# A change to a kernel

A Trainium2 kernel in raw Bass. Each change is traced through the code before it is run; then its result is given, and at the end why.

## The inputs

From the reference program:

~~~python
D_MODEL = 1024
BATCH = 1
SEQ = 256
DEPTH = 2
HEAD_DIM = 64
NSA_HEADS = 4
DIFF_HEADS = 4
FOX_HEADS = 8
NSA_WIDTH = NSA_HEADS * HEAD_DIM
DIFF_WIDTH = DIFF_HEADS * HEAD_DIM
FOX_WIDTH = FOX_HEADS * HEAD_DIM
MIX_WIDTH = NSA_WIDTH + DIFF_WIDTH + FOX_WIDTH
NSA_KV_HEADS = 1
NSA_GROUP = NSA_HEADS // NSA_KV_HEADS
NSA_BRANCHES = 3
CMP_BLOCK = 32
CMP_STRIDE = 16
CMP_HIDDEN = 256
SLC_BLOCK = 64
SLC_TOPK = 16
WINDOW = 512
DIFF_QK_DIM = HEAD_DIM // 2
DIFF_V_DIM = HEAD_DIM
D_FF = 2752
PLE_DIM = 256
ROPE_THETA = 10000.0
QUERY_BLOCK = 128
SLC_QUERY_BLOCK = 32
LN_EPS = 1e-5
NEG_BIG = -1e30
DEEPNORM_ALPHA = (2.0 * DEPTH) ** 0.25
DEEPNORM_BETA = (8.0 * DEPTH) ** -0.25
IN_SPLITS = (
    NSA_WIDTH,
    6 * NSA_KV_HEADS * HEAD_DIM,
    NSA_BRANCHES * NSA_HEADS,
    2 * DIFF_HEADS * DIFF_QK_DIM,
    2 * DIFF_HEADS * DIFF_QK_DIM,
    DIFF_HEADS * DIFF_V_DIM,
    FOX_WIDTH, FOX_WIDTH, FOX_WIDTH,
    FOX_HEADS,
)
IN_COLS = sum(IN_SPLITS)
N_MOD = 9
def setup_inputs(seed=0):
    out = dict(first_inputs(seed))
    for name, value in second_inputs(seed + 1).items():
        if name != "x":
            out[name + "_2"] = value
    return out
def setup_inputs(seed=0):
    import zlib
    import numpy as np
    out = dict(_drawn_inputs(seed))
    spreads = {}
    factors = {'fox_b_f': 51.448,
     'nsa_pos_k': 200.0,
     'nsa_pos_v': 200.0,
     'nsa_phi_k1': 28.798,
     'nsa_phi_k2': 28.361,
     'diff_lambda': 5.678,
     'diff_subln_g': 176.418,
     'ple_b_gate': 22.853,
     'conv_pw1_b_2': 8.0,
     'conv_dw_b_2': 6.09,
     'conv_ln_g_2': 3.005,
     'conv_ln_b_2': 8.0,
     'conv_pw2_b_2': 5.129,
     'attn_sink_2': 8.0,
     'nsa_phi_v1': 3.256,
     'nsa_phi_v2': 2.95}
    for name, (base, spread) in spreads.items():
        noise = np.random.default_rng([zlib.crc32(name.encode()), seed]).standard_normal(out[name].shape)
        drawn = base * np.exp(spread * noise) if base else spread * noise
        out[name] = __import__('jax').numpy.asarray(drawn.astype(out[name].dtype))
    for name, factor in factors.items():
        out[name] = (out[name] * factor).astype(out[name].dtype)
    return out
~~~

## The kernel

This version passes the check below. Parts that the changes do not touch are left out, as marked.

~~~python
import math
from contextlib import ExitStack
import numpy as np
import concourse.bass as bass
from concourse import mybir
P = 128
D = 1024
KT = D // P
S = 256
ST = S // P
DEPTH = 2
FF = 2816
FT = FF // P
Q = 512
RING = 11
STEPS = 11
LOOPS = FT // STEPS
AHEAD = 8
GROUPS = 18
NEG = -1e30
ALPHA = (2.0 * DEPTH) ** 0.25
CMP_BLOCK, CMP_STRIDE = 32, 16
NC = (S - CMP_BLOCK) // CMP_STRIDE + 1
HID = 256
# ... lines 25 to 30 stand in the diff
F32 = mybir.dt.float32
F32R = mybir.dt.float32r
ALU = mybir.AluOpType
ACT = mybir.ActivationFunctionType
AX = mybir.AxisListType
(T_CMP, T_KSLC, T_KWIN, T_FORGET, T_NQ, T_DQ, T_DK, T_FQ, T_FK) = (0, 1, 2, 3, 4, 6, 8, 10, 14)
PROJ_SCALE = [1.0, 1.0, 64 ** -0.5, 32 ** -0.5, 1.0, 64 ** -0.5, 64 ** -0.5, 1.0, 1.0]
V_SLC, V_WIN, V_DIFF, V_FOX, V_ALL = 0, 64, 128, 384, 896
def columns():
    widths = [("ident", P), ("swap64", P), ("swap32", P), ("swapax", P), ("mean", P), ("row_sel", 2), ("low", P), ("high", P),
              ("nsa_cos", S), ("nsa_sin", S), ("diff_cos", S), ("diff_sin", S), ("ax_cos", S), ("ax_sin", S),
              ("cmp_add", ST * NC), ("cmp_mul", ST * NC), ("kc_cos", NC), ("kc_sin", NC),
# ... lines 43 to 53 left out
def lay_constants(inp):
    place, width = columns()
    c = np.zeros((P, width), np.float32)
    def put(name, a, rows=slice(0, P)):
        s, w = place[name]
        c[rows, s:s + w] = a
# ... lines 60 to 86 left out
    seen = (ends[None, None, :] <= np.arange(S).reshape(ST, P).T[:, :, None])
# ... lines 88 to 117 left out
def stream():
    def ffn(key):
        for t in range(FT):
            if t % STEPS == 0:
                yield ("up", key, t, 8, False)
            elif t % STEPS > 1:
# ... lines 124 to 128 left out
    fills = [("ada", l, g, 8, True) for l in range(DEPTH) for g in range(GROUPS)][::-1]
    for l in range(DEPTH):
        yield from ffn(("ffn1", l))
        yield fills.pop()
# ... lines 133 to 140 left out
        yield fills.pop()
        yield from (("rows", ("w_out", l), t, 2, False) for t in range(KT - 2))
        yield ("rows", ("w_out", l), KT - 2, 4, False)
        yield fills.pop()
        yield from ffn(("ffn2", l))
        yield fills.pop()
# ... lines 147 to 150 left out
        if l == DEPTH - 1:
            yield fills.pop()
    for l in range(DEPTH):
        yield fills.pop()
        yield from ffn(("ffn1_2", l))
        yield fills.pop()
        if l == 0:
            for t in range(KT):
                for a in range(2):
                    yield ("up_half", ("conv", 0), (t, a), 2, False)
                    yield fills.pop()
            yield fills.pop()
            yield fills.pop()
            yield ("tile", ("pw2", 0), 0, 4, False)
            yield from (("tile", ("pw2", 0), t, 2, False) for t in range(2, KT))
            yield fills.pop()
        else:
# ... lines 168 to 170 left out
            for _ in range(LATE_FILLS):
                yield fills.pop()
            yield fills.pop()
            yield from tiles(("wo", 0), KT)
        yield from ffn(("ffn2_2", l))
    assert not fills
def raw_quarters():
    return [raw for _, _, _, n, raw in stream() for _ in range(n)]
def lay_weights(inp):
# ... lines 180 to 226 left out
    items = list(stream())
# ... lines 228 to 235 left out
    for kind, key, t, n, _ in items:
# ... lines 237 to 239 left out
        elif kind == "up_half":
# ... lines 241 to 243 left out
        elif kind in ("down", "rows"):
            w = once(kind, key, lambda: by_k(down(key) if kind == "down" else matrix(key)))
            parts = [w[:, i, a * Q:a * Q + Q] for a in range(2) for i in range(t, t + n // 2)]
        elif kind == "tile":
            w = once("tile", key, lambda: by_k(matrix(key)))
            parts = [w[:, 4 * a:4 * a + 4, i * P:i * P + P].reshape(P, -1) for a in range(2) for i in range(t, t + n // 2)]
        elif kind == "values":
            parts = [once("values", key, lambda: by_k(matrix(key)))[:, :, 2 * t * P:2 * t * P + 2 * P].reshape(P, -1)]
        elif kind == "ada":
            parts = [once("ada", key, lambda: by_k(inp["ada_w_2"][key]))[:, :, t * Q:t * Q + Q].reshape(P, -1)]
        elif kind == "phi":
            parts = [np.concatenate([inp[m][key].reshape(CMP_BLOCK, 64, HID).transpose(1, 0, 2)
                                     for m in ("nsa_phi_k1", "nsa_phi_v1")], axis=0).reshape(P, -1)[:, t * n * Q:(t + 1) * n * Q]]
        elif kind == "phi2":
            k2, v2 = by_k(inp["nsa_phi_k2"][key]), by_k(inp["nsa_phi_v2"][key])
            parts = [np.concatenate([k2, k2], axis=2).reshape(P, -1), np.zeros((P, Q - 2 * P), np.float32), v2.reshape(P, -1)]
        elif kind == "ple_p":
# ... lines 261 to 280 left out
    def __call__(self, sem, n=1):
# ... lines 282 to 285 left out
def build(nc, weights, consts, norms, x_in, tokens_in, ctx_in, out, n_quarters):
# ... lines 287 to 289 left out
    with ExitStack() as stack:
        def sb(name, shape, dt=F32):
            return stack.enter_context(nc.sbuf_tensor(name, shape, dt))
        def sem(name):
            return stack.enter_context(nc.semaphore(name))
        ps = stack.enter_context(nc.psum_tensor("ps", [P, 8, 512], F32))
# ... lines 296 to 309 left out
        mods = sb("mods", [P, NMOD, KT, 2])
# ... lines 311 to 358 left out
        square = hidden
# ... lines 360 to 367 left out
        def c(name, rows=slice(0, P)):
            s, w = place[name]
            return cst[rows, s:s + w]
# ... lines 371 to 384 left out
        normed_by_act = sem("normed_by_act")
        normed_by_dve = sem("normed_by_dve")
        x_turned = sem("x_turned")
        quarter_done = sem("quarter_done")
        high_ready = sem("high_ready")
        low_ready = sem("low_ready")
        silu_ready = sem("silu_ready")
        hidden_ready = sem("hidden_ready")
        h_high = sem("h_high")
        h_low = sem("h_low")
        z_ready = sem("z_ready")
        stat_ready = sem("stat_ready")
# ... lines 397 to 402 stand in the diff
        scaled_ready = sem("scaled_ready")
        norm_ready = sem("norm_ready")
        shifted = sem("shifted")
        in_ready = sem("in_ready")
        sig_ready = sem("sig_ready")
        res_ready = sem("res_ready")
        dve_step = sem("dve_step")
        act_step = sem("act_step")
        stored = sem("stored")
        result_ready = sem("result_ready")
        proj_ready = sem("proj_ready")
# ... lines 414 to 467 left out
        rows_turned = sem("rows_turned")
        cols_taken = sem("cols_taken")
# ... lines 470 to 499 left out
        def fills_before(l, n):
            return GROUPS * l + 6 * n + (4 if (n, l) != (2, 1) else 6)
        def has_fill(n, l):
            return (n, l) != (2, 1)
# ... lines 504 to 522 left out
        def pieces(T):
            return [(k, h, cols) for k in range(KT) for h, cols in enumerate(halves(T))]
# ... lines 525 to 560 left out
        def _(sp):
            def load(n, source):
                sp.dma_start(raw[:, n, :], source).then_inc(landed[n], 16)
            def slot_free(q, lap=None):
                before = q - RING
                if RAW[before]:
                    sp.wait_ge(quarter_done, before + 1 + RING)
                else:
                    n = sum(not a for a in RAW[:before + 1])
# ... lines 570 to 591 left out
        class PE:
            def __init__(self, pe):
# ... lines 594 to 596 left out
                self.fills = 0
                self.turns = 0
# ... lines 599 to 619 left out
            def quarter(self, lap=None):
                q, lo = self.q, self.split + 1
                assert not RAW[q]
# ... lines 623 to 626 left out
            def raw_quarter(self):
                q = self.q
                assert RAW[q]
# ... lines 630 to 634 left out
            def group(self, outs, T, lap=None, coming=None, halves=(0, 1)):
                for a in halves:
                    quarters = []
                    for i in range(4):
                        k = 4 * a + i
                        for n, (o, first) in enumerate(outs):
# ... lines 641 to 655 left out
            def ffn(self, T, rms=False):
# ... lines 657 to 687 left out
                        self.done(m)
                for _ in range(2):
                    pe.wait_ge(h_low, self.seen(h_low))
                for a in range(2):
                    two = [self.quarter(), self.quarter()]
                    for i in range(4):
                        d = 4 * a + i
                        for n, (h, lo) in enumerate(two):
                            w = (h[:, i * P:i * P + P], lo[:, i * P:i * P + P])
                            hs = split_at(FT - 2 + n, T)
                            m = self.mm3(y_tile(T, d), w, hs, False, n == 1, skip_group_check=True)
                            if i == 3:
# ... lines 700 to 706 stand in the diff
                    h, lo = lhs(f)
                    return self.mm3(ps[:, 4 + 2 * t + a, :], (h[:, rows], lo[:, rows]), w, first, last, skip_group_check=True)
                for f in range(n - 2):
                    ready(f)
                    for a in range(2):
                        w = self.quarter()
                        for t in range(ST):
                            m = product(t, a, f, w, f == 0, False)
                        self.done(m)
                ready(n - 2)
                ready(n - 1)
                w = [[self.quarter() for _ in range(2)] for _ in range(2)]
# ... lines 719 to 731 left out
            def power(self, T, bank, k):
                n = T // 4
                for j in range(4):
                    m = self.mm(ps[32 * j:32 * j + 32, bank, 0:n], c("mean")[:, 0:32], square[:, k, j * n:j * n + n], k == 0, k == KT - 1,
                                skip_group_check=True)
                if k == KT - 1:
                    m.then_inc(stat_ready, 1)
            def power_of(self, T, k):
                self.pe.wait_ge(sq_ready, self.seen(sq_ready))
                self.power(T, 0, k)
            def spread(self, T, bank):
                n = T // 4
                self.pe.wait_ge(recip_ready, self.seen(recip_ready))
                for part in range(2):
                    for half in range(2):
                        rows = slice(32 * (2 * half + part), 32 * (2 * half + part) + 32)
                        self.mm(ps[:, bank + half, part * n:part * n + n], c("mean", rows), std[rows, 0:n], True, True).then_inc(rstd_ready, 1)
# ... lines 749 to 757 stand in the diff
                if self.turns:
                    self.pe.wait_ge(cols_taken, self.turns)
                self.turns += 1
                self.pe.wait_ge(rows_taken, self.turns)
                for i in range(4):
                    m = self.mm(ps[:, bank, 2 * i:2 * i + 2], row_buf[:, i * P:i * P + P], c("row_sel"), True, True)
                m.then_inc(rows_turned, 1)
# ... lines 765 to 778 stand in the diff
                    self.mm(ps[:, bank, :], r(ident_r[:]), r(low_r[:].unsqueeze(1).broadcast_to([P, 4, P])), True, True, skip_group_check=True)
            def fills_out(self):
                if self.fills:
                    self.pe.wait_ge(rows_taken, self.fills)
                if self.turns:
                    self.pe.wait_ge(cols_taken, self.turns)
            def post_norm(self, scale, eps, g, b):
                pe, seen = self.pe, self.seen
                def turn(t, k):
                    at = k % 2 * S + t * P
                    return nc.tensor.transpose(ps[:, 4 + k // 2, at:at + P], tokens_block(t, k), c("ident"))
                self.fill(2, 3)
                pe.wait_ge(z_ready, seen(z_ready, 4))
                pe.wait_ge(normed_by_act, seen(normed_by_act))
                for k in range(KT):
                    turn(0, k)
                pe.wait_ge(normed_by_dve, seen(normed_by_dve))
                for k in range(KT):
                    if k == 4:
                        pe.wait_ge(normed_by_act, seen(normed_by_act))
                    m = turn(1, k)
                    if k % 2 == 1:
# ... lines 801 to 818 stand in the diff
                self.group([(ps[:, d, 0:S], True) for d in range(4)], S, coming=coming)
                w = [self.raw_quarter() for _ in range(4)]
                p = self.raw_quarter()
                for k in range(2):
                    for a in range(2):
                        for i in range(4):
                            d = 4 * a + i
                            m = self.mm(y_tile(S, d), w[2 * k + a][:, i * P:i * P + P], p[:, k * S:k * S + S], k == 0 and d % 2 == 0, k == 1,
                                        skip_group_check=True)
                        m.then_inc(quarter_done, 2 if k and a else 1)
                for d in range(4, KT):
                    self.pe.wait_ge(sig_ready, self.seen.now(sig_ready) + d - 3)
# ... lines 831 to 835 left out
            def mixer(self, l):
# ... lines 837 to 945 left out
                def scores(first):
# ... lines 947 to 953 left out
                    for m in range(2):
                        for n, (a, b) in enumerate(((high_at, high_at), (low_at, high_at), (high_at, low_at))):
                            for j in pair:
                                qt, kt, p0, wd, _, _ = JOBS[j][1][m]
                                rows = slice(p0, p0 + wd)
                                self.mm(ps[:, score_bank(j), m * S:m * S + kw], r(a(qt)[rows, 0, own]), r(b(kt)[rows, 0, 0:kw]),
                                        m == 0 and n == 0, False, skip_group_check=True)
                    for j in pair:
                        for m in range(2):
                            p0, wd, _, fh = JOBS[j][1][m][2:]
                            rows = slice(p0, p0 + wd)
                            if fh is not None:
                                self.mm(ps[:, score_bank(j), m * S:m * S + kw], r(pick_r[rows, fh:fh + 1].broadcast_to([64, P])), r(forget_r[rows, 0:kw]),
# ... lines 967 to 971 left out
                def blocks(j):
                    t, maps, _, _ = JOBS[j]
                    return [(m, kb, m * S + kb * P, v) for m, (_, _, _, _, v, _) in enumerate(maps) for kb in range(t + 1)]
                self.jobs(len(JOBS), 2, scores, blocks, lambda j, kb, v: val[:, kb, v:v + 64], lambda j: JOBS[j][0] + 1)
                pe.wait_ge(out_taken, seen.now(out_taken))
                self.stream(10)
# ... lines 978 to 981 left out
            def values(self, o, rows):
                for a in range(4):
                    h, lo = self.quarter()
                    for t in rows:
                        for i in range(2):
                            k = 2 * a + i
                            at = 256 * (t - rows[0])
# ... lines 989 to 991 left out
            def jobs(self, n, maps, scores, blocks, v_of, kbs):
                pe, seen = self.pe, self.seen
                e0, p0, o0 = seen.now(exp_done), seen.now(probs_t_ready), seen.now(out_taken)
                for j in range(n + 3):
# ... lines 996 to 999 left out
                    if 2 <= j <= n + 1:
# ... lines 1001 to 1004 left out
                        for i, (m, kb, at, v) in enumerate(blocks(a)):
                            o = nc.tensor.transpose(ps[:, 3 + a % 2, i * P:i * P + P], probs[:, a % 3, at:at + P], c("ident"))
                        o.then_inc(turned, 1)
                    if j >= 3:
# ... lines 1009 to 1012 left out
                        for i, (m, kb, at, v) in enumerate(blocks(a)):
                            o = self.mm(ps[:, 5 + a % 2, m * P:m * P + P], probs_t[:, a % 2, i * P:i * P + P],
                                        v_of(a, kb, v).unsqueeze(1).broadcast_to([P, 2, 64]), kb == 0, kb == kbs(a) - 1)
                        o.then_inc(out_ready, 1)
                seen(exp_done, maps * n), seen(probs_t_ready, n), seen(out_taken, n)
            def turn_heads(self):
                pe, seen = self.pe, self.seen
                pe.wait_ge(heads_whole, seen(heads_whole))
                for t in range(ST):
                    for b in range(2):
                        for i in range(4):
                            o = nc.tensor.transpose(ps[:, 2 * t + b, i * P:i * P + P], heads[:, t, (4 * b + i) * P:(4 * b + i) * P + P], c("ident"))
                        o.then_inc(heads_turned, 1)
                pe.wait_ge(in_ready, seen(in_ready, 4))
# ... lines 1027 to 1033 stand in the diff
                pe, seen = self.pe, self.seen
                coming = self.coming_input(512)
                for n in range(KT):
                    if n >= 2:
                        pe.wait_ge(conv_taken, seen.now(conv_taken) + n - 1)
                    for a in range(2):
                        self.group([(ps[:, 2 * (n % 2) + g, :], True) for g in range(2)], 512, coming=coming if n == 0 else None, halves=(a,))
                        self.fill(6, 7)
                seen(conv_taken, KT)
                self.fill(6, 7)
                self.fill(6, 7)
                for k in range(KT):
                    self.stat(512, 0, z_ready, conv_out, k)
                self.stream(12, 2)
                for k in range(KT):
                    if k % 2 == 0:
                        pe.wait_ge(sq_ready, seen(sq_ready))
                    self.power(512, 1, k)
                self.stream(6, 2)
                self.spread(512, 4)
                self.stream(14, 2)
                coming = self.coming_input(S)
                self.fills_out()
# ... lines 1057 to 1063 stand in the diff
                seen(in_ready, 2 * KT)
                self.group([(ps[:, 0, 0:S], True), (ps[:, 0, S:512], False)], S, coming=[i0 + 2 * k + 1 for k in range(KT)])
                pe.wait_ge(in_ready, seen.now(in_ready))
                for n in range(2, 10):
                    o = ps[:, n // 2, n % 2 * S:n % 2 * S + S] if n < 8 else ps[:, 4 + n % 2, :]
                    self.tile(o, S if n < 8 else 512)
                self.fills_out()
                for a in range(4):
                    h, lo = self.quarter()
                    for t in range(4):
                        for i in range(2):
                            k = 2 * a + i
# ... lines 1076 to 1089 left out
                def scores(first):
                    pair = (first, first + 1)
                    for n, (a, b) in enumerate(((zh, zh), (zl, zh), (zh, zl))):
                        for j in pair:
                            t, p, g, i = JOBS2[j]
                            rows = slice(64 * i, 64 * i + 64)
                            at = S * (4 * p + g) + t * P
                            self.mm(ps[:, score_bank(j), :], r(flat(a)[rows, at:at + P]), r(flat(b)[rows, 2048 + 512 * p:2048 + 512 * p + 512]),
                                    n == 0, False, skip_group_check=True)
                    for j in pair:
                        t = JOBS2[j][0]
                        self.mm(ps[:, score_bank(j), P:2 * P] if t == 0 else ps[:, score_bank(j), 0:P], r(ident_r[:]), r((low_r if t == 0 else high_r)[:]),
                                False, True, skip_group_check=True).then_inc(score_ready, 1)
                def v_of(j, kb, v):
                    t, p, g, i = JOBS2[j]
                    return v_at[:, kb, 64 * (2 * p + i):64 * (2 * p + i) + 64]
                self.jobs(len(JOBS2), 1, scores, lambda j: [(0, kb, kb * P, None) for kb in range(4)], v_of, lambda j: 4)
                self.fill(7, 4)
                self.turn_heads()
# ... lines 1109 to 1116 stand in the diff
            stages(PE(pe))
        class Act:
            def __init__(self, act):
                self.act, self.seen = act, Seen()
                self.by_tile = False
                self.q = 0
                self.s = 0
                self.n = 0
                self.fills = 0
                self.taken = 0
            def f(self, out, in_, func, **kw):
                return nc.scalar.activation(out, in_, func, **kw)
# ... lines 1129 to 1141 left out
            def ahead(self, n=0):
                while self.s < self.q + n + AHEAD:
                    self.high()
# ... lines 1145 to 1168 left out
            def ffn(self, T, rms=False):
# ... lines 1170 to 1172 left out
                self.take_rows()
# ... lines 1174 to 1195 left out
            def take_rows(self):
                if self.taken == self.fills:
                    return
                self.act.wait_ge(quarter_done, self.rows_at + RING)
                if self.taken:
                    self.act.wait_ge(rows_turned, self.taken)
                self.taken += 1
                self.f(row_buf[:], ps[:, self.rows_bank, :], ACT.Copy).then_inc(rows_taken, 1)
            def fill(self, rows=4, cols=6):
                self.take_rows()
                self.q += KT
                self.rows_at, self.rows_bank = self.q, rows
                self.fills += 1
            def root_first(self):
                self.f(spare[:], c("eps")[:, 0:1], ACT.Sqrt)
            def roots_of(self, T, bank):
                self.f(std[:, 0:T // 4], ps[:, bank, 0:T // 4], ACT.Sqrt, bias=c("eps")[:, 4:5], scale=1.0 / D).then_inc(std_ready, 1)
            def scaled(self, T, func, bias, splits):
# ... lines 1214 to 1219 stand in the diff
            def post_norm(self, scale, eps, g, b):
                act, seen = self.act, self.seen
                self.root_first()
                self.fill(2, 3)
                for t in range(ST):
                    act.wait_ge(moments_ready, seen(moments_ready))
                    self.f(root[:, t:t + 1], mean_var[:, t, 1:2], ACT.Sqrt, bias=c("eps")[:, eps:eps + 1]).then_inc(std_ready, 1)
                    act.wait_ge(unit_ready, seen(unit_ready))
                    own = tokens(t) if t == 0 else tokens(t, 2, 2)
                    self.f(own, own, ACT.Identity, bias=unit[:, t, 1:2], scale=unit[:, t, 0:1]).then_inc(normed_by_act, 1)
                for k in range(KT):
                    act.wait_ge(shifted, seen(shifted))
                    self.f(r(zh[:, k, 0:S]), x[:, k, 0:S], ACT.Copy).then_inc(norm_ready, 1)
                    if k < 2:
                        self.ahead(2 * k - 6)
                    if k == 2:
                        self.take_rows()
                    if k in (3, 5, 7):
                        self.ahead(k // 2 - 4)
                seen(in_ready, KT)
            def pre_norm(self, T, n, l):
                act, seen = self.act, self.seen
# ... lines 1242 to 1247 stand in the diff
                    if (n, l) != (0, 0) or k % 2 == 0:
                        act.wait_ge(res_ready, seen(res_ready, T // S if (n, l) != (0, 0) else 1))
                    self.f(square[:, k, 0:T], x[:, k, 0:T], ACT.Square).then_inc(sq_ready, 1)
                if self.by_tile:
                    self.q += 2 * KT
                    self.by_tile = False
                if has_fill(n, l):
                    self.fill(6, 7)
                elif self.taken < fills_before(l, n):
                    self.take_rows()
                self.ahead(-7 if T == 512 else -5)
# ... lines 1259 to 1269 stand in the diff
                self.take_rows()
                for d in range(KT):
                    if d < 4:
                        self.act.wait_ge(quarter_done, self.q + 5 + d + RING)
                        if d == 3:
                            self.q += 13
                            self.ahead(2)
                    else:
                        self.used(2)
                    self.f(square[:, d, 0:S], ps[:, d % 4, d // 4 * S:d // 4 * S + S], ACT.Sigmoid,
                           bias=c(f"ple_b{l}")[:, d:d + 1]).then_inc(sig_ready, 1)
                if l == DEPTH - 1:
                    self.fill()
            def mixer(self, l):
                act, seen = self.act, self.seen
                self.ahead(4)
                self.take_rows()
# ... lines 1287 to 1354 left out
                self.take_rows()
# ... lines 1356 to 1392 left out
            def conv(self):
# ... lines 1394 to 1407 left out
                for n in range(1, KT):
                    act.wait_ge(conv_taken, seen.now(conv_taken) + n + 1)
                    for t in range(SIDES[n]):
# ... lines 1411 to 1415 left out
                        if n == KT - 1:
                            if t in (2, 7):
                                self.fill(6, 7)
                            if t == 11:
                                self.take_rows()
# ... lines 1421 to 1426 left out
                        if t == 5:
                            self.take_rows()
# ... lines 1429 to 1438 left out
                for k in range(0, KT, 2):
                    act.wait_ge(dev_ready, seen(dev_ready))
                    self.f(square[:, k:k + 2, :], conv_out[:, k:k + 2, :], ACT.Square).then_inc(sq_ready, 1)
# ... lines 1442 to 1450 left out
            def attention(self):
# ... lines 1452 to 1472 left out
                self.take_rows()
# ... lines 1474 to 1481 left out
                self.take_rows()
                self.turn_heads()
                self.by_tile = True
            def finish(self):
                act, seen = self.act, self.seen
                self.root_first()
                for k in range(KT):
                    act.wait_ge(res_ready, seen(res_ready))
                    self.f(square[:, k, 0:S], x[:, k, 0:S], ACT.Square).then_inc(sq_ready, 1)
# ... lines 1491 to 1495 left out
        class Dve:
            def __init__(self, dve):
# ... lines 1498 to 1503 left out
                self.fills = 0
                self.taken = 0
# ... lines 1506 to 1526 left out
            def ahead(self, n=0):
                while self.s < self.q + n + AHEAD:
                    self.low()
# ... lines 1530 to 1577 left out
            def y_wait(self, T, d):
                if self.by_tile and self.paired and d < 2:
                    self.used(1 if d else 3)
                elif self.by_tile:
                    self.used(2 if T == 512 else 4)
                elif d % 4 == 3:
# ... lines 1584 to 1586 left out
            def take_cols(self, bank):
                if self.taken == self.fills:
                    return
                g = self.taken % GROUPS
                self.taken += 1
                self.dve.wait_ge(rows_turned, self.taken)
                nc.vector.tensor_copy(mods_raw[:].rearrange("p a k c -> p (a k c)")[:, 8 * g:8 * g + 8], ps[:, bank, 0:8]).then_inc(cols_taken, 1)
                if g % 2 == 1:
                    self.dve.wait_ge(cols_taken, self.taken)
                    self.modulation((self.taken - 1) // GROUPS, g // 2)
            def fill(self, rows=4, cols=6):
                self.take_cols(cols)
                self.q += KT
                self.fills += 1
            def filled(self):
                self.q += KT
                self.fills += 1
            def modulation(self, l, at):
                b = c(f"ada_b{l}")[:, at * KT:at * KT + KT].unsqueeze(2).broadcast_to([P, KT, 2])
                i = self.tt(mods[:, at], mods_raw[:, at], b, ALU.add)
                if at % 3 == 1:
                    self.link(i)
                    gn = c(f"norm_g{l}")[:, at // 3 * KT:at // 3 * KT + KT].unsqueeze(2).broadcast_to([P, KT, 2])
                    i = self.stt(mod_a[:, at // 3], mods[:, at], 1.0, gn, ALU.add, ALU.mult)
                elif at in (2, 8):
                    self.link(i)
                    i = self.ts(mods[:, at], mods[:, at], 0.5, None, ALU.mult)
                i.then_inc(mods_ready, 1)
            def tokens_wait(self):
                if self.norms == 0:
                    self.dve.wait_ge(tokens_landed, 16)
                elif self.norms % 3 == 0:
# ... lines 1619 to 1621 left out
            def post_norm(self, scale, eps, g, b):
                v, seen = self.dve, self.seen
                end = self.q + RING
                pending = self.taken < self.fills
# ... lines 1626 to 1628 left out
                def moments_of(t, a):
# ... lines 1630 to 1635 left out
                    self.stt(z, z, scale, y, ALU.mult, ALU.add).then_inc(z_ready, 1)
# ... lines 1637 to 1653 left out
                for m in range(KT + 1):
                    if m < KT:
                        if m % 2 == 0:
                            v.wait_ge(x_turned, seen(x_turned))
                        self.ts(x[:, m, 0:S], turned_x(m), g[:, m:m + 1], b[:, m:m + 1], ALU.mult, ALU.add).then_inc(shifted, 1)
                    if m >= 1:
# ... lines 1660 to 1665 left out
                        if k == 2 and pending:
                            self.take_cols(3)
                        if k in (3, 5, 7):
                            self.ahead(k // 2 - 4)
                self.ahead()
            def recip_of(self, T):
                self.dve.wait_ge(std_ready, self.seen(std_ready))
                nc.vector.reciprocal(std[:, 0:T // 4], std[:, 0:T // 4]).then_inc(recip_ready, 1)
            def pre_norm(self, T, n, l):
                v, seen = self.dve, self.seen
                if (n, l) == (0, 0):
                    v.wait_ge(ctx_landed, 16)
# ... lines 1678 to 1688 stand in the diff
                rstd = ps[:, 4:6, 0:T // 2]
                items = pieces(T)
                per = T // S
                for m in range(len(items) + 1):
                    if m < len(items):
                        k, h, cols = items[m]
                        if T == 512:
                            self.stt(wide[:, k, cols], x[:, k, cols], mod_a[:, n, k, h:h + 1], rstd[:, h], ALU.mult, ALU.mult).then_inc(scaled_ready, 1)
                        else:
                            self.stt(in_halves(wide[:, k, cols]), in_halves(x[:, k, cols]), mod_a[:, n, k, h:h + 1], rstd, ALU.mult, ALU.mult).then_inc(scaled_ready, 1)
                    if m >= 1:
                        k, h, cols = items[m - 1]
# ... lines 1701 to 1707 stand in the diff
                    self.take_cols(7)
                self.ahead()
            def ple(self, l):
                v, seen = self.dve, self.seen
                self.ahead()
                projected = self.q + 13 + RING
                for n in range(4):
                    self.ahead(4)
                    self.q += 9 if n == 1 else 4
                    v.wait_ge(sig_ready, seen(sig_ready, 2))
                    if n == 0:
                        v.wait_ge(quarter_done, projected)
                    self.link(self.tt(square[:, 2 * n:2 * n + 2, 0:S], square[:, 2 * n:2 * n + 2, 0:S], y_bank(n), ALU.mult))
                    self.tt(x[:, 2 * n:2 * n + 2, 0:S], x[:, 2 * n:2 * n + 2, 0:S], square[:, 2 * n:2 * n + 2, 0:S], ALU.add).then_inc(res_ready, 1)
# ... lines 1722 to 1724 left out
            def rotate(self, x2, bank, name):
# ... lines 1726 to 1731 left out
                self.tt(x2, x2, t, ALU.add).then_inc(rope_ready, 1)
                v.wait_ge(rope_ready, seen(rope_ready))
            def mixer(self, l):
# ... lines 1735 to 1739 left out
                nc.vector.tensor_reduce(lam_s[:, 0:2], lam_t[:].rearrange("p (a b) -> p a b", a=2), AX.X, ALU.add).then_inc(lam_in, 1)
# ... lines 1741 to 1755 left out
                for half in range(2):
                    rows = slice(64 * half, 64 * half + 64)
                    a = raw[rows, :]
                    window = bass.AP(a.tensor, a.offset, [list(a.ap[0]), [1, CMP_BLOCK], [CMP_STRIDE, NC]])
                    pos = c(f"pos{l}", rows).unsqueeze(2).broadcast_to([64, CMP_BLOCK, NC])
                    self.tt(block_kv[rows, :, NC * half:NC * half + NC], window, pos, ALU.add).then_inc(blocks_ready, 1)
                self.used(4)
                v.wait_ge(proj_ready, pr0 + 2)
                self.link(self.ts(fl[:, 3, :], proj[0:8, T_FORGET, :], c(f"fox_b{l}", slice(0, 8)), None, ALU.add))
# ... lines 1765 to 1773 left out
                nc.vector.tensor_tensor_scan(forget, fl[:, 3, :], fl[:, 3, :], 0.0, ALU.add, ALU.bypass).then_inc(forget_ready, 1)
                v.wait_ge(lam_act, seen(lam_act))
                self.link(self.stt(lam_s[:, 2:3], lam_s[:, 1:2], -lam_init, lam_s[:, 0:1], ALU.add, ALU.subtract))
# ... lines 1777 to 1803 left out
                self.tt(kc[:], kc[:], kc_t[:], ALU.add).then_inc(kc_ready, 1)
# ... lines 1805 to 1807 left out
                add = c("cmp_add").rearrange("p (t c) -> p t c", t=ST).unsqueeze(2).broadcast_to([P, ST, 2, NC])
                for i in range(2):
                    src = ps[:, 4 + i, 0:64].rearrange("p (t s c) -> p t s c", t=ST, s=2)[:, :, :, 0:NC]
                    self.link(self.tt(sc[:, :, i:4:2, 0:NC], src, add, ALU.add))
# ... lines 1812 to 1815 left out
                self.link(nc.vector.tensor_reduce(cmp_s[:], s3, AX.X, ALU.add))
# ... lines 1817 to 1844 left out
                def take(j, b):
# ... lines 1846 to 1859 left out
                    else:
# ... lines 1861 to 1863 left out
                        self.link(self.tt(dst, dst, half, ALU.add))
# ... lines 1865 to 1873 left out
                nc.vector.tensor_reduce(rms[:].rearrange("p (t h) -> p t h", t=ST), sq, AX.X, ALU.add).then_inc(rms_in, 1)
# ... lines 1875 to 1886 left out
            def turn_heads(self):
                v, seen = self.dve, self.seen
                for t in range(ST):
                    for b in range(2):
                        v.wait_ge(heads_ready, seen(heads_ready))
                        rows = slice(t * P, t * P + P)
                        self.tt(r(zl[:, 4 * b:4 * b + 4, rows]), ps[:, 2 * t + b, :].rearrange("p (k q) -> p k q", k=4),
                                zh[:, 4 * b:4 * b + 4, rows], ALU.subtract).then_inc(in_ready, 1)
# ... lines 1895 to 1911 left out
            def residual(self, T, g):
                v, seen = self.dve, self.seen
                assert self.taken >= GROUPS * (self.residuals // 3) + 2 * g + 2
                self.residuals += 1
                for k, h, cols in pieces(T):
                    if h == 0 and (T == 512 or k % 2 == 0):
                        self.y_wait(T, k if T == 512 else k + 1)
                    self.stt(x[:, k, cols], y_tile(T, k)[:, cols], mods[:, g, k, h:h + 1], x[:, k, cols], ALU.mult, ALU.add).then_inc(res_ready, 1)
                v.wait_ge(res_ready, seen(res_ready, KT * T // S))
            def conv(self):
# ... lines 1922 to 1927 left out
                def gate(n):
                    v.wait_ge(sig_ready, seen(sig_ready))
                    self.stt(conv_in[:, n, :, PAD:PAD + S], ps[:, 2 * (n % 2), :].rearrange("p (a s) -> p a s", a=2), c("pw1_b")[:, n:n + 1],
                             gated[:, n % 2, :].rearrange("p (a s) -> p a s", a=2), ALU.add, ALU.mult).then_inc(conv_taken, 1)
# ... lines 1932 to 1946 left out
                for n in range(KT):
# ... lines 1948 to 1950 left out
                    if n == 0:
                        self.link(self.ts(acc, conv_in[:, n, :, 0:S], w[:, n, 0:1], c("conv_b")[:, n:n + 1], ALU.mult, ALU.add))
# ... lines 1953 to 1955 left out
                    for t in range(first, TAPS):
                        last = t == TAPS - 1
                        i = self.stt(part if last else acc, conv_in[:, n, :, t:t + S], w[:, n, t:t + 1], part if n and t == first else acc, ALU.mult, ALU.add)
# ... lines 1959 to 1969 left out
                        if n >= KT - 2 and t == TAPS - 4 or n == 0 and t in (3, PAD - 1, 17, 24, TAPS - 1) or 0 < n < KT - 2 and t in (first + 6, TAPS - 4):
                            self.take_cols(7)
# ... lines 1972 to 1990 left out
                self.link(self.tt(cmp_s[:], c("pw2_b"), mods[:, 5, :, 0], ALU.mult))
                self.link(self.tt(cmp_m[:], c("pw2_b"), mods[:, 5, :, 1], ALU.mult))
                for k, h, cols in pieces(512):
                    i = self.ts(x[:, k, cols], x[:, k, cols], (cmp_s, cmp_m)[h][:, k:k + 1], None, ALU.add)
                self.link(i)
                self.by_tile = self.paired = True
            def low_by_pool(self, n):
                for q in range(self.q, self.q + n):
                    assert not RAW[q] and q >= self.s - n
# ... lines 2000 to 2002 left out
            def attention(self):
# ... lines 2004 to 2026 left out
                def take(j, b):
# ... lines 2028 to 2030 left out
                    self.link(self.tt(sums[:, j, 0:1], sums[:, j, 0:1], sink_e[:, j:j + 1], ALU.add))
# ... lines 2032 to 2047 left out
        def _(dve):
            stages(Dve(dve))
        @block.gpsimd
        def _(pool):
            pool.dma_start(x[:, :, S:512], tokens_in).then_inc(tokens_landed, 16)
            first = 0
            for kind, key, _, n, _ in stream():
                if key == ("conv", 0):
                    break
                first += n
            starts = [first + (2 + KT) * h for h in range(2 * KT)]
            def low_of(n, i):
# ... lines 2060 to 2065 stand in the diff
                pool.wait_ge(norm_gb_landed, 16 * (m + 1))
                for t in range(ST):
                    nc.gpsimd.tensor_tensor(tokens(t), tokens(t), norm_gb[:, 0], ALU.mult).then_inc(pool_step, 1)
                for t in range(ST):
                    pool.wait_ge(pool_step, ST * m + t + 1)
                    i = nc.gpsimd.tensor_tensor(tokens(t), tokens(t), norm_gb[:, 1], ALU.add)
# ... lines 2072 to 2077 stand in the diff
            for i in range(2):
                low_of(2, i)
            for n in range(1, KT):
                part = conv_out[:, n, :]
                for t in range(SIDES[n]):
                    at = side_before[n] + t
                    pool.wait_ge(side_product, at + 1)
                    if at:
                        pool.wait_ge(side_added, at)
                    if t == 0:
                        nc.gpsimd.tensor_scalar(part, side[:, at % 4, :], c("conv_b")[:, n:n + 1], None, ALU.add).then_inc(side_added, 1)
                    else:
                        nc.gpsimd.tensor_tensor(part, part, side[:, at % 4, :], ALU.add).then_inc(side_added, 1)
                    if t in (1, 2) and n < KT - 1:
                        low_of(n + 1, 1 + t)
# ... lines 2093 to 2098 stand in the diff
def kernel(**inputs):
    import concourse.bacc as bacc
    from concourse.bass_utils import run_bass_kernel_spmd
    inp = {k: np.asarray(v) for k, v in inputs.items()}
    weights = lay_weights(inp)
    n_quarters = weights.shape[0]
    arrays = {
        "weights": weights,
        "consts": lay_constants(inp),
        "norms": lay_norms(inp),
        "x_in": lay_rows(inp["x"]),
        "tokens_in": lay_tokens(inp["x"]),
# ... lines 2111 to 2119 left out
~~~

## The check

Each version is built for the chip and then run in the instruction-level simulator with its race detector on. The run must end, and the outputs must be finite and agree with the reference within bounds. A version can fail by a data race, a semaphore race, a deadlock, NaN or inf, wrong values, a read of memory that it has not written, or a refusal by the build. The simulator fills memory that was never written with NaN and refuses most reads of bytes that still belong to an earlier tile.

## Change 1, to the kernel above

~~~diff
--- before.py
+++ after.py
@@ -25,6 +25,7 @@
 TAPS = 31
 SIDES = (0, 7, 9, 9, 9, 9, 9, 13)
 LATE_FILLS = 3
+SUMMED = 6
 PAD = (TAPS - 1) // 2
 NMOD = 9
 PITCH = 32
@@ -397,6 +398,7 @@
         y_ready = sem("y_ready")
         dev_ready = sem("dev_ready")
         sq_ready = sem("sq_ready")
+        power_summed = sem("power_summed")
         std_ready = sem("std_ready")
         recip_ready = sem("recip_ready")
         rstd_ready = sem("rstd_ready")
@@ -700,7 +702,6 @@
                                 self.done(m)
                         if i < 3 and (T == 512 or d % 2 == 1):
                             m.then_inc(y_ready, 1)
-                        self.follow(T, d)
             def rows_product(self, n, lhs, ready):
                 def product(t, a, f, w, first, last):
                     rows = slice(t * P, t * P + P)
@@ -749,9 +750,14 @@
                     if part == 0:
                         self.pe.wait_ge(rstd_ready, self.seen.now(rstd_ready) + 2)
                 self.seen(rstd_ready, 4)
-            def follow(self, T, d):
-                if d >= 2:
-                    self.power_of(T, d - 2)
+            def summed_power(self, T, early=False):
+                self.seen(sq_ready, SUMMED)
+                self.pe.wait_ge(power_summed, self.seen(power_summed, SUMMED - 1))
+                self.power(T, 0, 0)
+                if early:
+                    self.turn_rows(2)
+                for k in range(SUMMED, KT):
+                    self.power_of(T, k)
             def turn_rows(self, bank):
                 if self.turns == self.fills:
                     return
@@ -765,14 +771,14 @@
             def fill(self, rows=4, cols=6):
                 self.turn_rows(cols)
                 self.fill_rows(rows)
-            def fill_rows(self, rows):
+            def fill_rows(self, rows, ks=range(KT)):
                 if self.fills == 0:
                     self.pe.wait_ge(cs_ready, 1)
-                for k in range(KT):
+                for k in ks:
                     w = self.raw_quarter()
                     strip = slice(32 * (k % 4), 32 * (k % 4) + 32)
                     self.done(self.mm(ps[strip, rows, :], cs[:, k, :], w, k < 4, k >= 4))
-                self.fills += 1
+                self.fills += KT - 1 in ks
             def stream(self, n, bank=5):
                 self.pe.wait_ge(masks_ready, 3)
                 for _ in range(n):
@@ -801,18 +807,25 @@
                         m.then_inc(x_turned, 1)
                 self.stream(4, 0)
             def pre_norm(self, T, n, l):
-                for k in range(KT) if (n, l) == (0, 0) else (6, 7):
-                    self.power_of(T, k)
+                early = has_fill(n, l) and self.turns < fills_before(l, n)
+                if not has_fill(n, l) and self.turns < fills_before(l, n):
+                    self.turn_rows(3)
+                if (n, l) == (0, 0):
+                    for k in range(KT):
+                        self.power_of(T, k)
+                else:
+                    self.summed_power(T, early)
                 if has_fill(n, l):
-                    self.turn_rows(7)
-                elif self.turns < fills_before(l, n):
-                    self.turn_rows(3)
-                assert self.turns >= fills_before(l, n)
-                self.stream(2, 1)
+                    self.fill_rows(6, range(0, 6))
+                else:
+                    self.stream(4, 1)
                 self.spread(T, 4)
                 if has_fill(n, l):
-                    self.fill_rows(6)
-                self.stream(4 if has_fill(n, l) else 12, 1)
+                    self.fill_rows(6, range(6, KT))
+                    if not early:
+                        self.turn_rows(7)
+                assert self.turns >= fills_before(l, n)
+                self.stream((4 if early else 1) if has_fill(n, l) else 12, 1)
             def ple(self, l):
                 coming = self.coming_input(S)
                 self.fills_out()
@@ -1027,7 +1040,6 @@
             def square_product(self, T, coming=None):
                 for d in range(KT):
                     self.tile(y_tile(T, d), T, coming=coming if d == 0 else None)
-                    self.follow(T, d)
             def residual(self, T, g):
                 pass
             def conv(self):
@@ -1057,7 +1069,6 @@
                 self.group([(y_tile(512, d), True) for d in range(2)], 512, coming=coming)
                 for d in range(2, KT):
                     self.tile(y_tile(512, d), 512)
-                    self.follow(512, d)
             def attention(self):
                 pe, seen = self.pe, self.seen
                 i0 = seen.now(in_ready)
@@ -1109,8 +1120,7 @@
                 self.fills_out()
                 self.square_product(S)
             def finish(self):
-                for k in (6, 7):
-                    self.power_of(S, k)
+                self.summed_power(S)
                 self.spread(S, 4)
         @block.tensor
         def _(pe):
@@ -1214,6 +1224,8 @@
                 for n, (k, h, cols) in enumerate(pieces(T)):
                     self.act.wait_ge(scaled_ready, self.seen(scaled_ready))
                     self.f(r(zh[:, k, cols]), self.src[:, k, cols], func, bias=bias(k, h)).then_inc(norm_ready, 1)
+                    if n == 1:
+                        self.take_rows()
                     if n in splits:
                         self.ahead(splits.index(n) - 4)
                 self.seen(in_ready, len(pieces(T)))
@@ -1242,6 +1254,7 @@
                 if (n, l) == (0, 0):
                     act.wait_ge(ctx_landed, 16)
                 self.root_first()
+                self.take_rows()
                 for k in range(KT):
                     if self.by_tile:
                         self.ahead(min(2 * k + 6, 2 * KT + 2))
@@ -1259,11 +1272,9 @@
                 act.wait_ge(stat_ready, seen(stat_ready))
                 self.roots_of(T, 0)
                 self.ahead(-5)
-                self.take_rows()
-                self.ahead(-4)
                 act.wait_ge(mods_ready, 9 * l + 3 * n + 1)
                 self.src = wide
-                self.scaled(T, ACT.Identity, lambda k, h: mods[:, 3 * n, k, h:h + 1], (1, 4, 7, 10) if T == 512 else (0, 2, 4, 6))
+                self.scaled(T, ACT.Identity, lambda k, h: mods[:, 3 * n, k, h:h + 1], (3, 5, 7, 10) if T == 512 else (0, 2, 4, 6))
                 self.ahead()
             def ple(self, l):
                 self.ahead()
@@ -1678,11 +1689,11 @@
                 early = self.taken < fills_before(l, n)
                 if has_fill(n, l):
                     self.filled()
+                if early:
+                    self.take_cols(2 if has_fill(n, l) else 3)
+                assert self.taken >= fills_before(l, n)
                 self.recip_of(T)
-                if early:
-                    self.take_cols(7 if has_fill(n, l) else 3)
-                assert self.taken >= fills_before(l, n)
-                self.ahead(-7 if T == 512 else -5)
+                self.ahead(-6 if T == 512 else -5)
                 v.wait_ge(mods_ready, 9 * l + 3 * n + 2)
                 v.wait_ge(rstd_ready, seen(rstd_ready, 4))
                 seen(stat_ready)
@@ -1701,7 +1712,7 @@
                         v.wait_ge(norm_ready, seen(norm_ready))
                         self.stt(r(zl[:, k, cols]), wide[:, k, cols], mods[:, 3 * n, k, h:h + 1], zh[:, k, cols], ALU.add, ALU.subtract).then_inc(in_ready, 1)
                         if k == 0 and h == per - 1:
-                            self.ahead(-4)
+                            self.ahead(-5 if T == 512 else -4)
                         if k in (1, 3, 5, 7) and h == per - 1:
                             self.ahead(k // 2 - 4)
                 if has_fill(n, l) and not early:
@@ -2060,6 +2071,12 @@
                 q = starts[2 * n + i // 2] + i % 2
                 pool.wait_ge(high_ready, sum(not a for a in RAW[:q + 1]))
                 nc.gpsimd.tensor_tensor(r(low[:, q % RING, :]), raw[:, q % RING, :], high[:, q % RING, :], ALU.subtract).then_inc(low_ready, 1)
+            def sum_squares(T, before, norms_before):
+                for k in range(1, SUMMED):
+                    pool.wait_ge(sq_ready, before + k + 1)
+                    if k > 1:
+                        pool.wait_ge(power_summed, norms_before * (SUMMED - 1) + k - 1)
+                    nc.gpsimd.tensor_tensor(square[:, 0, 0:T], square[:, 0, 0:T], square[:, k, 0:T], ALU.add).then_inc(power_summed, 1)
             for m in range(2 * DEPTH):
                 pool.wait_ge(shifted, KT * (m + m // 2 + 1))
                 pool.dma_start(norm_gb[:].rearrange("p a b c -> p (a b c)"), norms[m]).then_inc(norm_gb_landed, 16)
@@ -2072,6 +2089,7 @@
                 i.then_inc(tokens_ready, 1)
             pool.wait_ge(shifted, KT * 3 * DEPTH)
             pool.dma_start(x[:, :, S:512], ctx_in).then_inc(ctx_landed, 16)
+            sum_squares(512, KT, 0)
             pool.wait_ge(low_ready, sum(not a for a in RAW[:starts[2]]))
             for i in range(4):
                 low_of(1, i)
@@ -2093,6 +2111,9 @@
                 if n < KT - 2:
                     low_of(n + 2, 0)
                     low_of(n + 2, 1)
+            squares = 2 * KT + KT // 2
+            for m, T in enumerate((512, 512, 512, S, S)):
+                sum_squares(T, squares + KT * m, m + 1)
             pool.wait_ge(result_ready, 1)
             pool.dma_start(out, wide[:, :, 0:S]).then_inc(stored, 16)
             pool.wait_ge(stored, 16)
~~~

### Trace

1. Hunks in order.
 - Constant `SUMMED = 6` and semaphore `power_summed` are added.
 - `follow` is removed from `ffn`, `square_product` and the conv output loop.
 - `summed_power` is added on PE. It reads `square[:, 0]` and writes bank 0, and it may turn rows into bank 2.
 - `fill_rows` takes a range `ks`.
 - PE `pre_norm` is reordered: turn to bank 2, 3 or 7, fill into bank 6, dummy stream into bank 1, spread into banks 4 and 5.
 - `finish` uses `summed_power`.
 - Act takes rows at the start of `pre_norm` and at `n == 1` in `scaled`, with new splits.
 - Dve takes columns before `recip_of` and changes its `ahead` arguments.
 - Pool gains `sum_squares`, called six times.

2. Do the Pool's `sq_ready` bases match? Norm (0,0) gives 8, and (1,0) gives 9..16. Conv's `range(0, KT, 2)` adds 4, making 20. Pool uses `sum_squares(512, KT, 0)`, base 8, then `squares = 2 * KT + KT // 2` = 20, 28, 36, 44, 52 for (2,0), (0,1), (1,1), (2,1) and finish. Widths 512, 512, 512, S, S fit attention narrowing to S. The bases agree with every printed increment.

3. Trips of `sum_squares`. k=1 waits `before + 2`, so squares 0 and 1 exist. k=2 waits `before + 3` and `power_summed` at `norms_before*5 + 1`. k=5 waits `before + 6` and `+4`. Only Act increments `sq_ready` and only Pool increments `power_summed`, so no wait can be met by a foreign increment. The operands are all SBUF, which GpSimd may use, and each core reads its own partitions.

4. PE side. `seen(sq_ready, SUMMED)` steps over six, then `seen(power_summed, SUMMED - 1)` waits for all five sums. `power(T, 0, 0)` starts the group. `power_of` for 6 and 7 waits counts 7 and 8, and k=7 stops it and raises `stat_ready`. Every square is summed exactly once, in fp32. At (0,0) the eight single steps remain and Pool is not involved.

5. Can `square` (also `hidden`) be overwritten while Pool reads it? Act's next writes follow its wait on `stat_ready`. That follows PE's wait on all `power_summed`, hence all Pool reads. PE's own read of `square[:, 0]` precedes `stat_ready` on its in-order matmul stream. Closed.

6. Does Pool's new position block something? The first call follows `ctx_in`, which norm (0,0) needs and which is already issued. Its `low_of(1, i)` comes after the sum and serves conv step n=1, which is later than norm (1,0). The other five calls come after the whole side loop, and before `result_ready`. No wait points backwards.

7. Fill counts. The stream's printed pops are 4 per first-phase layer plus 1, so 9 before (0,0). This assumes the left-out lines hold none; 9 + 21 + 6 = 36 agrees with `assert not fills`. `fills_before(0,0)` is 4, so `early` is false there, and ignoring it in the `(0, 0)` branch costs nothing. At (1,0) the need is 10 while `turns` is 9, so `early` holds. At (2,0), (0,1), (1,1) the needs are 16, 22, 28 against about 28, 29, 30. At (2,1) it is 36 against 35, served by `turn_rows(3)`.

8. (0,0) by hand. Act's new `take_rows` takes fill 9, and `fill(6, 7)` makes `fills` 10. PE fills quarters 0..5, spreads, fills 6 and 7, then `turn_rows(7)` makes turn 9, waiting `rows_taken >= 9`, already given. Act at `n == 1` waits for the fill and `rows_turned >= 9`, then takes row 10. PE does not wait for row 10 here, so there is no cycle. Dve takes column 9 from bank 7 after the loop.

9. (1,0), early. `turn_rows(2)` waits `cols_taken >= 9` and `rows_taken >= 10`, both given at (0,0). Dve's `take_cols(2)` waits `rows_turned >= 10`, and group 9 being odd yields modulation 4, hence `mods_ready` 5 as Dve requires. The bank agrees on both engines. Is bank 2 still a residual output? PE has waited for squares 0..5, each after `res_ready`, so tile 2 has been read.

10. (2,1): `turn_rows(3)` now stands before any square. Can bank 3 still be in use? `turn_heads` used banks 0..3, but their readers raise `in_ready`, which the product needs. For S the ple code puts gates in banks 0..3 and pairs of y tiles elsewhere, while `turned_x` and rstd use banks from 4. `y_tile` itself is left out, so this is an inference, though ple cannot work otherwise. `fills_out` before the product has already given `rows_taken` 36.

11. `self.fills += KT - 1 in ks` parses as `(KT - 1) in ks`: False for 0..5, True for 6..7, so one per fill. Matmuls with k<4 start and k>=4 stop, per 32-row strip. Spread between them touches banks 4 and 5 only, so the open strips of bank 6 keep their bits; the Trainium skill's PSUM page states that clearing is per bank and quadrant.

12. Bank 6 rows are now taken after the first norm pieces, not before. Could the next group overwrite them? The first group starts on `in_ready` of k=0. Banks 4 and 5 still hold rstd and bank 7 is still to be read by Dve, so a four-output group fits 0..3. The printed conv and attention groups use banks 0..3. Later groups follow all `in_ready`, hence Act's take. The ffn's bank lines are left out.

13. A bank conflict? The PSUM page forbids two engines in one bank and quadrant at once. During the take Act reads 6, Dve reads 4 and 5, PE writes 7 and 1. During the roots Act reads 0 while PE writes 6 or 1. During the early column copy Dve reads 2 and PE writes 0. All are disjoint.

14. Ring depth. With q0 the first fill quarter, Dve `ahead(-6)` reaches q0+9, needing q0-2 freed and Act's highs, which Act's later `ahead(-5)` supplies to q0+10. Dve at piece 3 (k=1) needs quarter q0+11; Act gives it at split n=3, when Dve has already issued scaled piece 4. Pieces 7, 11, 15 meet splits 5, 7, 10. That high needs fill q0 done, which precedes spread. For S, split 0 serves Dve's `ahead(-4)`. No cycle forms.

15. Act's extra `take_rows` at the start of `pre_norm` (2,0), after conv: conv's fills at t=2 and t=7 and the take at t=11 leave `taken == fills`, so it returns.

16. Weighing: no printed line breaks an order or count. The riskiest access is Pool's in-place sum in `square[:, 0]`, closed by `self.pe.wait_ge(power_summed, ...)` together with `stat_ready`. Remaining doubt lies in the left-out ffn banks and `y_tile`. The forecast is a pass.

Verdict before the run: it passes the check (chance of passing: 83 in 100).

### Result

The version failed with a data race.

~~~text
PsumBankConflict: PSUM bank conflict (core 0): PE WRITE(ps) and the earlier DVE READ(ps) both use PSUM bank 6, partitions 0-31, and nothing orders them: the earlier instruction is DVE instruction #1485 and engine PE is only synchronized with DVE instructions through #1484.
Prior Instruction I-27285 : DVE TensorCopy wait:S[rows_turned]>=8 out=[dt.float32@mods_raw_set+56:[[144, 128], [1, 8]]] in=[dt.float32@ps_set+3072:[[4096, 128], [1, 8]]]  update:S[cols_taken]++1
Current Instruction I-10022 :  PE Matmult wait:S[quarter_landed7]>=1184 out=[dt.float32@ps_set+3072:[[4096, 32], [1, 512]]] in=[dt.float32@raw_set+3584:[[5632, 128], [1, 512]], dt.float32@cs_set:[[256, 128], [1, 32]]] start_tensor_calc=True stop_tensor_calc=False tile_size=(128, 32) tile_position=(0, 0)  update:S[quarter_done]++1
~~~

## Trying a fix

Dve's `TensorCopy` waits for `rows_turned` 8 and writes `mods_raw` at 56, so `g` is 7: it is `take_cols` reading column 8 from bank 6. The PE write is the first matmul of a bank-6 fill, k=0. By step 7's count nine fills precede norm (0,0), so turn 8 was made into bank 6 by the ninth `fill()`. Formerly `turn_rows(7)` preceded `fill_rows(6)`, and its `cols_taken` wait covered that copy. The change moved it behind both fill parts when `early` is false, and neither the squares nor `power_of` stands for the copy. Step 8 checked only `rows_taken`. A repair can wait for `cols_taken` before `fill_rows(6, range(0, 6))`; moving the turn back would undo the change. With `early`, `turn_rows(2)` already waits; `fill` turns first.

~~~diff
--- before.py
+++ after.py
@@ -817,4 +817,6 @@
                     self.summed_power(T, early)
                 if has_fill(n, l):
+                    if not early:
+                        self.pe.wait_ge(cols_taken, self.turns)
                     self.fill_rows(6, range(0, 6))
                 else:
~~~

At (0,0) `turns` is 8, so PE now waits for the very copy named before it writes bank 6. The kernel before the change waited for the same count just after the powers, so Dve can reach it and no cycle arises. At (2,0), (0,1) and (1,1) the awaited columns were taken earlier. No quarter or semaphore count changes. The remaining risk is a later hidden fault: the moved row take beside the left-out ffn banks, or the new `ahead` arguments. Chance of passing: 77 in 100.

The patched version passed the check.

The run confirms that a wait for the pending columns before bank 6 is filled clears the conflict and exposes no second fault; the patched version was not run on a chip. It cures the fault, keeps the whole change, and gives up only the unsafe overlap of copy and fill at (0,0). At the later norms the wait was not tested alone. "Moving the turn back would undo the change" is too strong: at (0,0) alone, `turn_rows(7)` in its old place, after the powers and before the first fill part, would also supply the wait and leave the split fill around `spread`. That form was not run.

## Why change 1 failed

The deciding rule, on the Trainium skill's PSUM page, is that two engines must not use one bank and quadrant at once. Before the change, `self.pe.wait_ge(cols_taken, self.turns)` inside `turn_rows(7)` kept the fill behind the reader of the previous turn's columns.

On a chip, overlap raises `PSUM_COLLISION` and spoils reads; an earlier write would also replace the modulation columns. Whether the two would meet there is not run.

The trace in hindsight. Step 8 went wrong. It says "`turn_rows(7)` makes turn 9, waiting `rows_taken >= 9`, already given", and drops the other wait in the same method, `cols_taken >= 8`. It also lists the fill of quarters 0..5 before that turn without asking who had last read bank 6.

Step 13 repeated the gap. It compared accesses within the norm ("During the take Act reads 6, Dve reads 4 and 5") and called all disjoint, assuming columns left by an earlier fill were already out.

The hunk's removed and kept lines show the old order `turn_rows(7)`, `spread`, `fill_rows(6)`, and the guard in `turn_rows` shows what the moved call carried. `fills_out` holds the same wait, but this norm does not call it.

Step 9 did count `cols_taken` at (1,0), where `turn_rows(2)` still precedes the fill. Step 16's claim that no printed line breaks an order is false.

To carry over. When a call is moved past a PSUM write, list every wait inside the call and ask which earlier reader of that bank each one kept the write behind, including a reader left pending by a previous phase.
